# A change to a kernel

A Trainium2 kernel in raw Bass. Each change is traced through the code before it is run; then its result is given, and at the end why.

## The inputs

From the reference program:

~~~python
D_MODEL = 2048
BATCH = 1
SEQ = 512
DEPTH = 1
N_MIXERS = 3
HEAD_DIM = 64
N_HEADS = D_MODEL // HEAD_DIM
BRANCH = N_HEADS * HEAD_DIM
N_KV_A = N_HEADS // 8
KV_A = N_KV_A * HEAD_DIM
WINDOW = 128
BLOCK = 128
NORM_EPS = 1e-6
NEG = -1e30
A_COLS = BRANCH + 2 * KV_A + BRANCH
B_COLS = 4 * BRANCH
C_COLS = 4 * BRANCH + N_HEADS
DEPTH_2 = 2
MEM_TOKENS = 256
EPS = 1e-6
ROPE_THETA = 10000.0
Q_BLOCK = 128
MLA_HEADS = D_MODEL // 256
QK_NOPE_DIM = 128
QK_ROPE_DIM = 64
QK_HEAD_DIM = QK_NOPE_DIM + QK_ROPE_DIM
V_HEAD_DIM = 128
Q_LORA_RANK = D_MODEL // 4
KV_LORA_RANK = D_MODEL // 8
MLA_WIDTH = MLA_HEADS * V_HEAD_DIM
CONV_WIDTH = D_MODEL // 4
CONV_K = 3
MEM_HEADS = 4
MEM_HEAD_DIM = D_MODEL // 16
MEM_WIDTH = MEM_HEADS * MEM_HEAD_DIM
MIX_WIDTH = MLA_WIDTH + CONV_WIDTH + MEM_WIDTH
IN_SPLITS = (Q_LORA_RANK, KV_LORA_RANK, QK_ROPE_DIM, CONV_WIDTH, CONV_WIDTH, CONV_WIDTH, MEM_WIDTH, MIX_WIDTH)
_drawn_inputs = setup_inputs
def setup_inputs(seed=0):
    out = dict(first_inputs(seed))
    for name, value in second_inputs(seed + 1).items():
        if name != "x":
            out[name + "_2"] = value
    return out
def setup_inputs(seed=0):
    import zlib
    import numpy as np
    out = dict(_drawn_inputs(seed))
    spreads = {}
    factors = {'q_norm_g_2': 8.0, 'kv_norm_g_2': 8.0, 'mem_norm_g_2': 8.0, 'post_norm_g_2': 3.068}
    for name, (base, spread) in spreads.items():
        noise = np.random.default_rng([zlib.crc32(name.encode()), seed]).standard_normal(out[name].shape)
        drawn = base * np.exp(spread * noise) if base else spread * noise
        out[name] = __import__('jax').numpy.asarray(drawn.astype(out[name].dtype))
    for name, factor in factors.items():
        out[name] = (out[name] * factor).astype(out[name].dtype)
    return out
~~~

## The kernel

This version passes the check below. Parts that the changes do not touch are left out, as marked.

~~~python
def build(nc, xT, memT, mem, pos, gains, gain_row, sinks, consts, window, w1, w2, out):
    from contextlib import ExitStack
    import numpy as np
    import concourse.bass as bass
    from concourse import mybir
    F32, F32R, I32 = mybir.dt.float32, mybir.dt.float32r, mybir.dt.int32
    ACT = mybir.ActivationFunctionType
    ALU = mybir.AluOpType
    AX = mybir.AxisListType
    P = 128
    D, S, MEM = 2048, 512, 256
    KT, TB, MB = D // P, S // P, MEM // P
# ... lines 13 to 18 left out
    LAYERS, MLA, MH, CT = 2, 8, 4, 4
# ... lines 20 to 33 left out
    IDENT, ONES, SLOPE, FREQ, PHASE, SIGN, C_COLS = 0, 128, 256, 288, 289, 290, 291
# ... lines 35 to 46 left out
        memory = p // N2 + (p % N2 >= QL)
# ... lines 48 to 54 left out
    X_PARTS = (slice(0, 2), slice(2, 4), slice(4, 8), slice(8, 12), slice(12, 16))
    FIRST = (slice(0, 512), slice(512, 1024), slice(1024, 2048))
    POSTN, PREN, QN, KVN = 2, 3, 4, 5
    def norm_no(l, which):
        return l * 4 + which
    SQ_LAYER = KT + KT + QRT + KVRT
    QUADS, BLK = P // 32, 32
    SEEN = 2 * TB - 1
    T1 = QUADS * 2 * SEEN * BLK
    ODD = KT // 2
# ... lines 65 to 72 left out
    def sq_no(l, which):
        return l * SQ_LAYER + (0, KT, 2 * KT, 2 * KT + QRT, SQ_LAYER)[which - 2]
    def loads_of(l, w):
        slot = w % XR
        return slot, l * len(range(slot, ODD, XR)) + (w // XR + 1)
# ... lines 78 to 80 left out
        .rearrange("l p c -> p l c")
    ctx = ExitStack()
    with ctx:
        free = [(nc.sbuf_base + 63) // 64 * 64]
        def sb(name, cols, dt=F32, at=None):
            if at is None:
                at = free[0]
                free[0] += (cols * 4 + 63) // 64 * 64
            return nc.alloc_sbuf_tensor_at(name, [P, cols], dt, offset=at)
        raw = [sb(f"raw{s}", CW) for s in range(2)]
        hi = [sb(f"hi{s}", CW, F32R) for s in range(2)]
        lo = [sb(f"lo{s}", CW, F32R) for s in range(2)]
        h_hi, h_lo = sb("h_hi", KT * S, F32R), sb("h_lo", KT * S, F32R)
        g0 = free[0]
        g = sb("g", KT * S)
        m0 = free[0]
        m_hi, m_lo = sb("m_hi", KT * MEM, F32R), sb("m_lo", KT * MEM, F32R)
# ... lines 98 to 108 stand in the diff
        sqacc, sq = sb("sqacc", S), sb("sq", 2 * S)
# ... lines 110 to 116 stand in the diff
        win = sb("win", TB * 256, at=m1 + 12288)
        memrow1 = sb("memrow1", D, at=m1 + 2048)
        memrow0, sqx = sb("memrow0", D, at=a0 + 8192), sb("sqx", 4 * S, at=a0)
        kt = sb("kt", 2 * S, at=a0)
        x_rows, x_piece = sb("x_rows", TB * D, at=m0), [sb(f"x_piece{n}", 4 * S, at=a0 + 8192 * n) for n in range(2)]
        prob_m = sb("prob_m", TB * MEM, at=m0 + 12288)
        qn_lo, kn_lo = sb("qn_lo", S, F32R, at=m0 + 12288), sb("kn_lo", S, F32R, at=m0 + 14336)
        qn_hi, kn_hi = sb("qn_hi", S, F32R, at=m1), sb("kn_hi", S, F32R, at=m1 + 2048)
        pt2, pt2_low = sb("pt2", TB * S, at=m0 + 12288), sb("pt2_low", TB * S, F32R, at=m0 + 12288)
        l_lo = sb("l_lo", (QRT + KVRT) * S, F32R, at=m1 + 4096)
        kr_lo, rot = sb("kr_lo", S, F32R, at=a0), sb("rot", S, at=a0 + 2048)
        k_hi, k_lo = sb("k_hi", 640, F32R, at=a0), sb("k_lo", 640, F32R, at=a0 + 2560)
        vcur, q1 = sb("vcur", 512, at=a0 + 5120), sb("q1", 2 * S, F32R, at=a0 + 7168)
        k_lo_all = sb("k_lo_all", 2 * S, F32R, at=a0 + 11264)
        htmp, xr = sb("htmp", HT * S, at=m0 + 12288), sb("xr", 2 * XR * S, at=a0)
        u = sb("u", S + 2, at=a0 + 4096)
        qacc, rxx = sb("qacc", S, at=a0 + 4096), sb("rxx", S, at=m1)
        qm_hi, qm_lo = sb("qm_hi", S, F32R, at=m1), sb("qm_lo", S, F32R, at=m1 + 2048)
        mv, mk = sb("mv", MB * 512, at=a0 + 8192), sb("mk", MH * MEM, at=a0 + 12288)
        mv_lo, mk_lo = sb("mv_lo", MB * 512, F32R, at=a0 + 8192), sb("mk_lo", MH * MEM, F32R, at=a0 + 12288)
# ... lines 137 to 145 left out
        ident, ones = cst[:, IDENT:IDENT + P], cst[:, ONES:ONES + P]
        ms, r, nt, half = st[:, 0:4], st[:, 4:8], st[:, 8:12], st[:, 12:16]
        mx, nm, ls, es, rl = (st[:, 16 + 8 * i:24 + 8 * i] for i in range(5))
        ss, r_rows = st[:, 56:58], st[:, 58:62]
        ssq, tot = st[:, 80:96], st[:, 96:100]
        r_sq, r_scale, r_minus = (st[:, 64 + 4 * i:68 + 4 * i] for i in range(3))
        acc = [ctx.enter_context(nc.psum_tensor(f"acc{s}", [P, 512], F32)) for s in range(2)]
        ov = [ctx.enter_context(nc.psum_tensor(f"ov{s}", [P, 512], F32)) for s in range(2)]
        sc = ctx.enter_context(nc.psum_tensor("sc", [P, 2048], F32))
        def bank(b, n=512, off=0):
            return sc[:, 512 * b + off:512 * b + off + n]
        def tile(t, n=S):
            return slice(t * n, (t + 1) * n) if isinstance(t, int) else bass.ds(t * n, n)
        last_sums = [[bank(b) for b in range(TB)], (acc[0][:, :], ov[1][:, :], acc[1][:, :], ov[0][:, :])]
# ... lines 160 to 172 left out
        def sem(name):
            return ctx.enter_context(nc.semaphore(name))
# ... lines 175 to 187 left out
        x_squared, x_added = sem("x_squared"), sem("x_added")
        diag_done, r_done, norm_link, half_set = (sem(n) for n in ("diag_done", "r_done", "norm_link", "half_set"))
# ... lines 190 to 217 left out
        def _(sp):
# ... lines 219 to 223 left out
            def load_x(c):
                part = slice(X_PARTS[c].start * S, X_PARTS[c].stop * S)
                sp.dma_start(g[:, part], xT[:, part]).then_inc(x_in[c], 16)
# ... lines 227 to 239 left out
            sp.dma_start(cst[:, :], consts).then_inc(consts_in, 16)
# ... lines 241 to 320 left out
            for n in range(2 * TB):
                part = tile(n, D // 2)
                sp.wait_ge(row_ready, n + 1)
                sp.dma_start(out[:, part], g[:, part]).then_inc(out_stored, 16)
            sp.wait_ge(out_stored, 2 * TB * 16)
        @block.gpsimd
        def _(pool):
# ... lines 328 to 377 left out
            for l in range(LAYERS):
                pool.wait_ge(y_hi_done, l * KT + KT)
                settle()
                if l == 0:
                    pool.dma_start(posi[:, :], pos.partition_broadcast(P)).then_inc(pos_in, 16)
                pool.dma_start(area[:, :], memT).then_inc(memory_in, 16)
                add_squares(sqacc, sq_no(l, POSTN), KT)
                root(norm_no(l, POSTN))
                root(norm_no(l, PREN))
                add_squares(qacc, sq_no(l, QN), QRT)
                root(norm_no(l, QN))
                add_first_squares(qacc, sq_no(l, KVN))
                root(norm_no(l, KVN))
# ... lines 391 to 399 left out
            for b in range(TB):
                pool.wait_ge(ms_done, norm_no(LAYERS, POSTN) + b + 1)
                pool.tensor_tensor(r[:, b:b + 1], ms[:, b:b + 1], half[:, b:b + 1], ALU.pow).then_inc(rs_done, 1)
        @block.tensor
        def _(pe):
# ... lines 405 to 438 left out
            def features_first():
                c, d, lag = chunk1(0), chunk1(1), 4
                def wait_piece(ch, k):
                    for n, part in enumerate(FIRST[:2]):
                        if k * P == part.start:
# ... lines 444 to 486 left out
                ins.then_inc(chunk_done, 1)
            def rows_low_last(c, tiles, to, x_hi, x_lo, n, meanwhile):
                pe.wait_ge(hi_done, c.n + 1)
                cols = CW // tiles
                for low_ in range(2):
                    if low_:
                        pe.wait_ge(lo_done, c.n + 1)
                    for b in range(n // P):
                        for pause, other in meanwhile:
                            if (low_, b) == pause:
                                other()
                        for j in range(tiles):
                            w, x = tile(j, cols), slice(j * n + b * P, j * n + (b + 1) * P)
                            if low_:
                                ins = pe.matmul(to(b), x_hi[:, x], lo[c.slot][:, w], start=False, stop=False)
                            else:
# ... lines 503 to 521 stand in the diff
            rows(chunk1(3), KT // 2, KT // 2, lambda b: bank(b, 256), h_hi, h_lo, S, ((1, lambda: spread(0, ov[0][:, :])),))
            def scores_first(i):
                pe.wait_ge(q_split, i + 1)
                pe.wait_ge(kcur_done, i * 3 + 3)
                for b in range(TB):
                    for par in range(2):
                        to = bank(2 * par + b // 2, 256, b % 2 * 256)
                        q, k = tile(par * TB + b, P), slice(b * P, b * P + 256)
                        pe.matmul(to, q1[:, q], k_hi[:, k], start=True, stop=False)
                        ins = pe.matmul(to, q1[:, q], k_lo[:, k], start=False, stop=True)
                ins.then_inc(scores1, 1)
            def values_first(i):
                pe.wait_ge(pt1_in, i * (QUADS * 16) + QUADS * 16)
                pe.wait_ge(vcur_done, i * 2 + 2)
                pe.wait_ge(y1, i + 1)
                for kb in range(TB):
                    at, n = 2 * kb * BLK, (2 if kb < TB - 1 else 1) * BLK
                    for par, rows_ in enumerate(HALVES):
                        to = ov[par][rows_, kb * P:kb * P + QUADS * n].rearrange("p (b a i) -> p a b i", a=QUADS, i=BLK)
# ... lines 541 to 545 left out
            def pair(i, first):
                features(chunk1(PAIR1, i), h_hi, h_lo,
                         meanwhile=[(9, lambda: spread(1, ov[1][:, 0:MEM], MEM, zt))] if first else [])
# ... lines 549 to 591 left out
            for l in range(LAYERS):
                out_product(l)
                def memory_keys(c, to, pause=0, meanwhile=None):
                    ch = chunk2(l, MEMORY + KEYS[c])
                    pe.wait_ge(lo_done, ch.n + 1)
                    for k in range(KT):
                        if k == pause and meanwhile is not None:
                            meanwhile()
                        w, x = tile(k, P), tile(k, MEM)
                        ins = passes(to, hi[ch.slot][:, w], lo[ch.slot][:, w], m_hi[:, x], m_lo[:, x], k == 0, k == KT - 1)
                    ins.then_inc(chunk_done, 1)
                def memory_values(c):
                    ch = chunk2(l, MEMORY + VALUES[c])
                    first, last = VALUES[c] == min(VALUES), VALUES[c] == max(VALUES)
                    pe.wait_ge(lo_done, ch.n + 1)
                    for b in range(MB):
                        for j in range(MVT[c]):
                            k = sum(MVT[:c]) + j
                            w, x = tile(j), slice(k * MEM + b * P, k * MEM + (b + 1) * P)
                            ins = passes(bank(2 + b), hi[ch.slot][:, w], lo[ch.slot][:, w], m_hi[:, x], m_lo[:, x],
                                         first and j == 0, last and j == MVT[c] - 1, True)
                    ins.then_inc(chunk_done, 1)
# ... lines 614 to 620 stand in the diff
                memory_keys(2, bank(1, MEM))
                memory_values(4)
                memory_keys(3, bank(1, MEM, MEM))
                memory_values(0)
                features_behind_x(chunk2(l, QL), chunk2(l, QL + 1), l * KT)
                features_low_last(chunk2(l, QL + 2), h_hi, h_lo)
# ... lines 627 to 643 stand in the diff
                    pe.wait_ge(mkv_lo_done, l * 2 + 1)
                    for b in range(TB):
                        q, k = tile(b, P), tile(c, MEM)
                        ins = passes(bank(b, MEM), qm_hi[:, q], qm_lo[:, q], mk_hi[:, k], mk_lo[:, k], True, True)
                    ins.then_inc(scores_m, 1)
                def turn_mem(c):
                    pe.wait_ge(probs_m, l * MH + (c + 1))
                    for b in range(TB):
                        for k in range(MB):
                            ins = pe.transpose(bank(b, P, k * P), prob_m[:, b * MEM + k * P:b * MEM + (k + 1) * P], ident)
                    ins.then_inc(turned_m, 1)
                def values_mem(c):
                    pe.wait_ge(ptm_done, l * MH + (c + 1))
                    pe.wait_ge(om_done, l * MH + (c + 1))
                    pe.wait_ge(mkv_lo_done, l * 2 + 2)
                    for k in range(MB):
                        w = slice(k * 512 + c * P, k * 512 + (c + 1) * P)
                        ins = passes(ov[0][:, :], mv_hi[:, w], mv_lo[:, w], ptm_hi[:, tile(k)], ptm_lo[:, tile(k)],
# ... lines 662 to 672 left out
                def project(c, j):
# ... lines 674 to 676 left out
                    for k in range(KVRT):
                        ins = product(c, ov[1][:, :], UK[j] + k * P, tile(k), k == 0, k == KVRT - 1)
                    return ins
                def project_pair(c):
                    for k in range(QRT):
                        product(c, bank(0), k * QW[0] + P, tile(KVRT + k), k == 0, k == QRT - 1)
                    for b in range(TB):
                        for k in range(KVRT):
                            ins = product(c, bank(1 + b // 2, 2 * P, b % 2 * 2 * P), UV + k * 2 * P,
                                          slice(k * S + b * P, k * S + (b + 1) * P), k == 0, k == KVRT - 1, True)
                    return ins
                def scores_head(no, i, j):
                    pe.wait_ge(v_done, l * (MLA // 2) + (i + 1))
                    pe.wait_ge(qk_done, no)
                    for b in range(TB):
                        q = tile(b, P)
                        passes(bank(b), qn_hi[:, q], qn_lo[:, q], kn_hi[:, :], kn_lo[:, :], True, False)
                        pe.matmul(bank(b), qr[:, q], kr_hi[:, :], start=False, stop=False)
                        pe.matmul(bank(b), qr[:, q], kr_lo[:, :], start=False, stop=True).then_inc(scores2, 1)
                def values_head(no, i, j):
                    pe.wait_ge((v_first_lo, v_second_lo)[j], l * (MLA // 2) + (i + 1))
                    pe.wait_ge(y_a, no)
                    to = ov[0][:, :].rearrange("p (h b a i) -> p a h b i", h=2, b=2, a=QUADS)
                    for k in range(TB):
                        if k % 2 == 0:
                            pe.wait_ge(pt2_lo, (no - 1) * 2 + (k // 2 + 1))
                        high_, low_ = (x[:, :].rearrange("p (a h k b i) -> p k a h b i", a=QUADS, h=2, k=TB, b=2)[:, k] for x in (pt_hi, pt2_low))
                        ins = passes(to, v_hi[:, tile(k, P)], v_lo[j][:, tile(k, P)], high_, low_, k == 0, k == TB - 1)
# ... lines 705 to 784 left out
        def _(act):
            def split(c, width=CW):
# ... lines 787 to 789 left out
                act.activation(hi[c.slot][:, 0:width], raw[c.slot][:, 0:width], ACT.Copy).then_inc(hi_done, 1)
# ... lines 791 to 795 left out
            def y_hi_tile(t):
                act.activation(h_hi[:, tile(t)], g[:, tile(t)], ACT.Copy).then_inc(y_hi_done, 1)
            act.wait_ge(gains_in, 16)
            act.activation(r_rows[:, 0:1], gn[:, 0:1], ACT.Copy)
            def split_first(s, n):
                act.wait_ge((first_in[s] + loaded[s:s + 1])[n], 16)
                act.activation(hi[s][:, FIRST[n]], raw[s][:, FIRST[n]], ACT.Copy)\
                    .then_inc(hi_first[s] if n < 2 else hi_done, 1)
            def x_squares(*pairs):
                for w in pairs:
                    if w >= 2:
                        act.wait_ge(x_added, w - 1)
                    act.activation(sqx[:, tile(w % 2, 2 * S)], g[:, tile(w, 2 * S)], ACT.Square).then_inc(x_squared, 1)
            def x_hi(part):
                act.wait_ge(x_in[X_PARTS.index(part)], 16)
                for t in range(part.start, part.stop):
                    act.activation(h_hi[:, tile(t)], g[:, tile(t)], ACT.Copy, scale=gn[:, col(PRE1 + t)]).then_inc(h_hi_done, 1)
# ... lines 813 to 833 left out
            for c in range(2):
                act.wait_ge(evacuated[chunk1(c).slot], 2)
                for j in range(2):
                    for half_ in range(2):
                        ins = act.activation(k_hi_all[HALVES[half_], tile(2 * c + j)], kt[HALVES[j], tile(c)], ACT.Copy)
                ins.then_inc(k_hi_in, 1)
            multiplied(chunk1(3))
            for b in range(TB):
                ins = act.activation(vall[:, tile(b, 256)], bank(b, 256), ACT.Copy, scale=r_rows[:, b:b + 1])
            ins.then_inc(v_in, 1)
            def q_hi(i, qc):
                act.wait_ge(evacuated[qc.slot], qc.accs + 1)
                act.wait_ge(scores1, i + 1)
                for par, half_ in enumerate(HALVES):
                    ins = act.activation(q1[half_, tile(par)], qt[half_, :], ACT.Copy)
                ins.then_inc(q_hi_done, 1)
            def exps_first(i):
                for par in range(2):
                    act.wait_ge(shift1, i * 2 + (par + 1))
                    for n in range(par * TB, par * TB + TB):
                        act.activation(prob1[:, tile(n, 256)], prob1[:, tile(n, 256)], ACT.Exp,
                                       bias=nm[:, n:n + 1], accum_out=ls[:, n:n + 1])
                    act.activation(es[:, tile(par, TB)], es[:, tile(par, TB)], ACT.Exp).then_inc(exp1, 1)
            def tanh_first(i, zc, first=False):
                act.wait_ge(evacuated[zc.slot], zc.accs + 1)
                if not first:
                    act.wait_ge(sg_done, i)
                act.activation(tz, zt[:, :], ACT.Tanh, scale=0.5).then_inc(tanh1, 1)
            def pair(i, first):
                qc, zc = chunk1(PAIR1, i), chunk1(PAIR1 + 1, i)
                split(zc)
                q_hi(i, qc)
                split(chunk1(PAIR1 + 2, i))
                exps_first(i)
# ... lines 868 to 873 stand in the diff
            split(q_b)
            q_hi(A, q_a)
            split(z_a)
            exps_first(A)
            split(z_b)
            q_hi(B, q_b)
            exps_first(B)
            split(wo_first)
            tanh_first(A, z_a)
            def early_y_hi_tiles(gates):
                act.wait_ge(h_half_read, gates)
                for t in range(EARLY):
                    y_hi_tile(t)
            def y_hi_tiles(nxt, last_ready, weights_at=KT, weights=None):
                for t in range(EARLY, KT // 2):
                    y_hi_tile(t)
                split(nxt)
# ... lines 891 to 906 left out
            def output_tile(l, t, slot, c, nxt, width=CW):
# ... lines 908 to 910 left out
                square(acc[c.slot][:, :], t + sq_no(l, POSTN), slot)
                act.activation(g[:, tile(t)], acc[c.slot][:, :], ACT.Copy).then_inc(evacuated[c.slot], 1)
            def m_hi_pair(l, w):
                act.wait_ge(m_normed, l * KT + (w * 2 + 2))
                act.activation(m_hi[:, tile(w)], area[:, tile(w)], ACT.Copy).then_inc(m_hi_done, 1)
            def output(l):
# ... lines 917 to 923 left out
                m_hi_pair(l, ODD - 1)
# ... lines 925 to 929 left out
            for l in range(LAYERS):
                output(l)
                split(chunk2(l, MEMORY + 1), MW[1])
                act.wait_ge(m_done, l * ODD + ODD)
# ... lines 934 to 936 left out
                for t in range(KT):
# ... lines 938 to 943 left out
                    act.activation(h_hi[:, tile(t)], g[:, tile(t)], ACT.Copy, scale=gn[:, col(l * GN + (GL + PRE + t))])\
                        .then_inc(h_hi_done, 1)
                    if t % 2 == 1:
# ... lines 947 to 949 left out
                        if w + XR < ODD:
                            reload_residual(l, w + XR)
                    if t == FIRST_SQUARES[1] + 2:
                        for n in range(2):
                            square(g[:, tile(FIRST_SQUARES[n])], sq_no(l, PREN) + n, n)
                for w in STORE_LAST:
                    act.dma_start(residual[:, col(l + 1), tile(w, 2 * S)], g[:, tile(w, 2 * S)]).then_inc(stored, 16)
                def latent(p, t):
                    c = chunk2(l, p)
                    multiplied(c)
                    act.activation(g[:, tile(t)], acc[c.slot][:, :], ACT.Copy).then_inc(evacuated[c.slot], 1)
                def latent_square(t, which, j):
                    c = chunk2(l, QL + j) if which == QN else chunk2(l, KVL + j)
                    act.wait_ge(evacuated[c.slot], c.accs + 1)
                    square(g[:, tile(t)], sq_no(l, which) + j, j % 2)
                def memory_keys(half_, src):
                    act.activation(mk[:, tile(half_)], src, ACT.Copy).then_inc(mk_in, 1)
# ... lines 967 to 970 left out
                for n in range(2, KT):
                    square(g[:, tile(SQUARES[n])], sq_no(l, PREN) + n, n % 2)
                memory_keys(0, ov[1][:, :])
                memory_keys(1, bank(1))
                act.activation(mv[:, :], sc[:, 1024:2048], ACT.Copy)
                latent(QL + 2, MLA + KVRT + 2)
                split(chunk2(l, KVL))
                for j in range(3):
                    latent_square(MLA + KVRT + j, QN, j)
                latent(QL + 3, MLA + KVRT + 3)
                split(chunk2(l, KVL + 1))
                latent_square(MLA + KVRT + 3, QN, 3)
                act.wait_ge(stored, (l + 1) * 16 * len(STORE_LAST))
                act.wait_ge(r_done, norm_no(l, PREN) + 1)
                act.activation(r_h, bank(1), ACT.Copy).then_inc(r_x_in, 1)
                latent(KVL, MLA)
                latent_square(MLA, KVN, 0)
                split(chunk2(l, KPE))
                latent(KVL + 1, MLA + 1)
                latent_square(MLA + 1, KVN, 1)
                def latent_hi(t, slot, count):
                    act.wait_ge(lat_normed, count)
                    act.activation(m_hi[:, tile(t)], htmp[:, tile(slot)], ACT.Copy).then_inc(lat_hi_done, 1)
# ... lines 994 to 997 left out
                for n in range(2):
                    ins = act.activation(kr_hi[64 * n:64 * n + 64, :], rot[0:64, :], ACT.Copy)
# ... lines 1000 to 1007 left out
                def turned_mem(c):
                    act.wait_ge(turned_m, l * MH + (c + 1))
                    for b in range(TB):
                        act.activation(ptm_hi[:, :].rearrange("p (k q) -> p k q", k=MB)[:, :, tile(b, P)],
                                       bank(b, MEM).rearrange("p (k q) -> p k q", k=MB), ACT.Copy).then_inc(ptm_hi_done, 1)
                for raw_, hi_ in ((mk, mk_hi), (mv, mv_hi)):
                    act.activation(hi_[:, :], raw_[:, :], ACT.Copy).then_inc(mkv_hi_done, 1)
                for c in range(MH):
# ... lines 1016 to 1020 left out
                    act.activation(qm_hi[:, :], acc[ch.slot][:, :], ACT.Copy).then_inc(qm_hi_done, 1)
# ... lines 1022 to 1024 left out
                    for b in range(TB):
                        ins = act.activation(prob_m[:, tile(b, MEM)], bank(b, MEM), ACT.Exp, scale=r_scale[:, b:b + 1],
                                             bias=nm[:, b:b + 1], accum_out=ls[:, b:b + 1])
                    ins.then_inc(exp_m, 1)
                def pt_high(no):
                    act.wait_ge(pt2_in, no * (QUADS * 16))
                    for n in range(2):
                        act.activation(keys_half(pt_hi, n), keys_half(pt2, n), ACT.Copy).then_inc(pt2_hi, 1)
                def head(i, j, first=False, last=False):
                    no = l * MLA + (i * 2 + (j + 1))
                    hc, ga, gb = (chunk2(l, HEAD + 3 * j + n, i, 6) for n in range(3))
                    def rotated():
                        if j == 0:
                            act.wait_ge(rot_link, l * MLA + (i * 2 + 2))
                        act.activation(qr[HALVES[j], :], rot[HALVES[j], :], ACT.Copy).then_inc(qr_hi_done, 1)
# ... lines 1040 to 1048 left out
                    act.activation(kn_hi[:, :], ov[1][:, :], ACT.Copy)
                    act.activation(qn_hi[:, :], acc[hc.slot][:, :], ACT.Copy).then_inc(qk_hi_done, 1)
                    if j == 0:
# ... lines 1052 to 1054 left out
                        for to, n in ((v_hi, 0), (v_raw[0], 0), (v_raw[1], 1)):
                            ins = act.activation(to[:, :].rearrange("p (k d) -> p k d", k=TB), both[:, :, n, :], ACT.Copy)
                        ins.then_inc(v_done, 1)
                    else:
                        act.activation(v_hi[:, :], v_raw[1][:, :], ACT.Copy).then_inc(v_second_hi, 1)
# ... lines 1060 to 1064 left out
                    for b in range(TB):
                        act.wait_ge(shift2, (no - 1) * TB + (b + 1))
                        act.activation(prob2[:, tile(b)], bank(b), ACT.Exp, scale=MLA_SCALE,
# ... lines 1068 to 1101 left out
        def _(dve):
            def split(c, width=CW):
                dve.wait_ge(hi_done, c.n + 1)
                dve.tensor_tensor(lo[c.slot][:, 0:width], raw[c.slot][:, 0:width], hi[c.slot][:, 0:width].bitcast(F32),
                                  ALU.subtract).then_inc(lo_done, 1)
            class Links:
                def __init__(self, sem_, start):
                    self.sem, self.start, self.n = sem_, start, 0
                def then(self, ins):
                    self.n += 1
                    ins.then_inc(self.sem, 1)
                    dve.wait_ge(self.sem, self.start + self.n)
            def newton(no, link, n=TB):
                dve.wait_ge(rs_done, no + 1)
                link.then(dve.tensor_tensor(nt[:, 0:n], r[:, 0:n], r[:, 0:n], ALU.mult))
                link.then(dve.tensor_tensor(nt[:, 0:n], nt[:, 0:n], ms[:, 0:n], ALU.mult))
                link.then(dve.tensor_scalar(nt[:, 0:n], nt[:, 0:n], -0.5, 1.5, ALU.mult, ALU.add))
                link.then(dve.tensor_tensor(r[:, 0:n], r[:, 0:n], nt[:, 0:n], ALU.mult))
            def diagonal(n=TB, diag=dg):
# ... lines 1121 to 1130 stand in the diff
            def latent_norm(no, link, count, features_):
                dve.wait_ge(sums_done, count)
                link.then(dve.tensor_tensor(nt, ov[0][:, 0:TB], r_sq, ALU.mult))
# ... lines 1134 to 1142 stand in the diff
                dve.sem_inc(m, 1)
            dve.wait_ge(gains_in, 16)
            def split_first(s, n):
                if n < 2:
                    dve.wait_ge(hi_first[s], n + 1)
                else:
                    dve.wait_ge(hi_done, s + 1)
                part = FIRST[n]
                dve.tensor_tensor(lo[s][:, part], raw[s][:, part], hi[s][:, part].bitcast(F32),
                                  ALU.subtract).then_inc(lo_first[s] if n < 2 else lo_done, 1)
            def x_lo(part):
                for t in range(part.start, part.stop):
                    dve.wait_ge(h_hi_done, t + 1)
                    dve.scalar_tensor_tensor(h_lo[:, tile(t)], g[:, tile(t)], gn[:, col(PRE1 + t)], h_hi[:, tile(t)].bitcast(F32),
                                             ALU.mult, ALU.subtract).then_inc((h_even, h_odd)[t % 2], 1)
            def add_x_squares(pairs):
                for w in pairs:
                    dve.wait_ge(x_squared, w + 1)
                    if w > 1:
                        dve.wait_ge(x_added, w)
                    a = sqx[:, 0:2 * S] if w == 1 else sq[:, :]
                    dve.tensor_tensor(sq[:, :], a, sqx[:, tile(w % 2, 2 * S)], ALU.add).then_inc(x_added, 2 if w == 1 else 1)
# ... lines 1165 to 1178 left out
            dve.wait_ge(x_added, ODD)
            dve.tensor_tensor(sqacc[:, :], sq[:, 0:S], sq[:, S:2 * S], ALU.add).then_inc(x_added, 1)
            split(chunk1(3))
            dve.wait_ge(consts_in, 16)
            token_norm(0, Links(norm_link, 0), 1, D)
            dve.tensor_copy(r_rows, r)
            split(chunk1(PAIR1))
            dve.wait_ge(r_done, 1)
            dve.tensor_copy(r_x[:, :], ov[0][:, :]).then_inc(r_x_in, 1)
# ... lines 1188 to 1194 left out
            norm(1, Links(norm_link, 4), D, ss, MB, zt)
            for c in range(2):
                dve.wait_ge(k_hi_in, c + 1)
                for j, half_ in enumerate(HALVES):
                    ins = dve.tensor_tensor(k_lo_all[half_, tile(c)], kt[half_, tile(c)],
                                            k_hi_all[half_, tile(2 * c + j)].bitcast(F32), ALU.subtract)
                ins.then_inc(k_lo_in, 1)
            def softmax_front(i):
                dve.wait_ge(scores1, i + 2)
                for par in range(2):
                    link = Links(soft1_link, i * 12 + par * 3)
                    half_, part = tile(par, 1024), tile(par, TB)
                    sink = snk[:, col(i * 2 + par)]
                    link.then(dve.scalar_tensor_tensor(prob1[:, half_], win[:, :], cst[:, col(i * 2 + (SLOPE + par))], sc[:, half_],
                                                       ALU.mult, ALU.add))
                    link.then(dve.tensor_reduce(mx[:, part], prob1[:, half_].rearrange("p (n k) -> p n k", n=TB), AX.X, ALU.max))
                    link.then(dve.tensor_scalar(mx[:, part], mx[:, part], sink, None, ALU.max))
                    dve.tensor_scalar(es[:, part], mx[:, part], -1.0, sink, ALU.mult, ALU.add)
                    dve.tensor_scalar(nm[:, part], mx[:, part], -1.0, None, ALU.mult).then_inc(shift1, 1)
            def softmax_back(i):
                for par in range(2):
                    link = Links(soft1_link, i * 12 + (6 + par * 3))
                    part = tile(par, TB)
                    dve.wait_ge(exp1, i * 2 + (par + 1))
                    link.then(dve.tensor_tensor(ls[:, part], ls[:, part], es[:, part], ALU.add))
                    link.then(dve.reciprocal(rl[:, part], ls[:, part]))
# ... lines 1221 to 1228 left out
            def y_first(i):
                dve.wait_ge(values1, i + 2)
                dve.wait_ge(sg_done, i + 1)
                for par in range(2):
                    rows_ = slice(HD * par, HD * par + HD)
                    ins = dve.scalar_tensor_tensor(g[rows_, tile(i)], ov[par][rows_, :], 0.5, sg[rows_, :], ALU.mult, ALU.mult)
                ins.then_inc(y1, 1)
            def q(i, qc):
# ... lines 1237 to 1240 left out
                for par, half_ in enumerate(HALVES):
                    ins = dve.tensor_tensor(q1[HALVES[1 - par], tile(par)], qt[half_, :], q1[half_, tile(par)].bitcast(F32),
                                            ALU.subtract)
                ins.then_inc(q_split, 1)
            def gate_first(i, zc, meanwhile=None):
                dve.wait_ge(chunk_done, zc.n + 1)
                dve.tensor_tensor(zt[:, :], acc[zc.slot][:, :], r_x[:, :], ALU.mult).then_inc(evacuated[zc.slot], 1)
# ... lines 1248 to 1250 left out
                dve.scalar_tensor_tensor(sg, tz, 1.0, zt[:, :], ALU.add, ALU.mult).then_inc(sg_done, 1)
# ... lines 1252 to 1261 left out
            def y_lo_tile(t, count):
                dve.wait_ge(y_hi_done, count)
                dve.tensor_tensor(h_lo[:, tile(t)], g[:, tile(t)], h_hi[:, tile(t)].bitcast(F32),
                                  ALU.subtract).then_inc(y_done, 1)
# ... lines 1266 to 1298 left out
            def m_normed_pair(l, w):
                for n in range(2):
                    x = tile(w * 2 + n, MEM)
                    normed(area[:, x], area[:, x], gn[:, col(l * KT + (w * 2 + n) + MEMG)], r_mem[:, :]).then_inc(m_normed, 1)
            def m_lo_pair(l, w):
                dve.wait_ge(m_hi_done, l * ODD + (w + 1))
                dve.tensor_tensor(m_lo[:, tile(w)], area[:, tile(w)], m_hi[:, tile(w)].bitcast(F32),
                                  ALU.subtract).then_inc(m_done, 1)
            rope = Links(rope_link, 0)
            def angles():
                ang, kf, tmp = cs[:, :], zt[:, :], dg[:, :]
                dve.wait_ge(pos_in, 16)
                rope.then(dve.tensor_copy(ang, posi[:, :]))
                rope.then(dve.tensor_scalar(ang, ang, cst[:, FREQ:FREQ + 1], None, ALU.mult))
                rope.then(dve.tensor_scalar(turns[:, :], ang, 1 / TWO_PI, None, ALU.mult))
                rope.then(dve.tensor_copy(kf, turns[:, :]))
                for part in (TURN_A, TURN_B, TURN_C):
                    rope.then(dve.scalar_tensor_tensor(ang, kf, -part, ang, ALU.mult, ALU.add))
                rope.then(dve.tensor_scalar(ang, ang, cst[:, PHASE:PHASE + 1], None, ALU.add))
# ... lines 1318 to 1322 left out
            def output(l):
# ... lines 1324 to 1335 left out
                m_lo_pair(l, ODD - 2)
                m_lo_pair(l, ODD - 1)
                if l == 0:
                    dve.wait_ge(sin_done, 1)
                    rope.then(dve.tensor_scalar(cs[:, :], cs[:, :], cst[:, SIGN:SIGN + 1], None, ALU.mult))
                split(chunk2(l, MEMORY), MW[0])
            dve.wait_ge(r_mem_done, 1)
            def x_scaled(t, l):
                normed(g[:, tile(t)], g[:, tile(t)], gn[:, col(l * KT + (t + POST))], bank(0)).then_inc(scaled, 1)
            for l in range(LAYERS):
# ... lines 1346 to 1349 left out
                token_norm(norm_no(l, POSTN), norm_links(l, POSTN), l * 4 + 2, D)
                split(chunk2(l, MEMORY + 2), MW[2])
                dve.wait_ge(r_done, norm_no(l, POSTN) + 1)
# ... lines 1353 to 1357 left out
                def h_low(t):
                    dve.wait_ge(h_hi_done, l * KT + (KT + t + 1))
                    dve.scalar_tensor_tensor(h_lo[:, tile(t)], g[:, tile(t)], gn[:, col(l * GN + (GL + PRE + t))],
                                             h_hi[:, tile(t)].bitcast(F32), ALU.mult, ALU.subtract).then_inc(h_done, 1)
# ... lines 1362 to 1374 left out
                def add_square(n):
                    dve.wait_ge(squared, sq_no(l, PREN) + (n + 1))
                    dve.wait_ge(added, sq_no(l, PREN) + (n + 2))
                    dve.tensor_tensor(sqacc[:, :], sqacc[:, :], sq[:, tile(n % 2)], ALU.add).then_inc(added, 1)
                dve.wait_ge(squared, sq_no(l, PREN) + 2)
                dve.tensor_tensor(sqacc[:, :], sq[:, 0:S], sq[:, S:2 * S], ALU.add).then_inc(added, 2)
# ... lines 1381 to 1389 left out
                link = norm_links(l, PREN)
                token_norm(norm_no(l, PREN), link, l * 4 + 3, D)
# ... lines 1392 to 1396 left out
                def latents(first, tiles, gain, r_b, before):
                    for n in range(tiles):
# ... lines 1399 to 1404 left out
                        dve.tensor_tensor(l_lo[:, x], htmp[:, tile(n % 2)], m_hi[:, x].bitcast(F32),
                                          ALU.subtract).then_inc(lat_done, 1)
                latent_norm(norm_no(l, QN), norm_links(l, QN), l * 4 + 4, QRT * P)
                split(chunk2(l, KPE))
                split(chunk2(l, CONV))
                dve.wait_ge(r_done, norm_no(l, QN) + 1)
# ... lines 1411 to 1413 left out
                latents(KVRT, QRT, QG, bank(0), 0)
                kc = chunk2(l, KPE)
                link = Links(kr_link, l * 4)
# ... lines 1417 to 1424 left out
                for half_ in HALVES:
                    ins = dve.tensor_tensor(kr_lo[half_, :], rot[0:64, :], kr_hi[0:64, :].bitcast(F32), ALU.subtract)
                ins.then_inc(evacuated[kc.slot], 1)
                split(chunk2(l, CONV + 1))
                latent_norm(norm_no(l, KVN), norm_links(l, KVN), l * 4 + 5, KVRT * P)
# ... lines 1430 to 1434 left out
                with dve.Fori(0, CT // 2) as i:
                    for j in range(2):
                        gc, xi, gb = (chunk2(l, CONV + 3 * j + n, i, 6) for n in range(3))
                        link = Links(conv_link, l * (4 * CT) + (i * 8 + 4 * j))
# ... lines 1439 to 1455 left out
                dve.wait_ge(r_done, norm_no(l, KVN) + 1)
# ... lines 1457 to 1459 left out
                latents(0, KVRT, KVG, bank(1), QRT)
                banks = sc[:, :].rearrange("p (b n) -> p b n", b=TB)
                for n, (raw_, hi_, lo_) in enumerate(((mk, mk_hi, mk_lo), (mv, mv_hi, mv_lo))):
                    dve.wait_ge(mkv_hi_done, l * 2 + (n + 1))
                    dve.tensor_tensor(lo_[:, :], raw_[:, :], hi_[:, :].bitcast(F32), ALU.subtract).then_inc(mkv_lo_done, 1)
                def ptm_low(c):
                    for b in range(TB):
                        dve.wait_ge(ptm_hi_done, (l * MH + c) * TB + (b + 1))
                        to, hi_, src = (x.rearrange("p (k q) -> p k q", k=MB) for x in (ptm_lo[:, :], ptm_hi[:, :].bitcast(F32), bank(b, MEM)))
                        ins = dve.tensor_tensor(to[:, :, tile(b, P)], src, hi_[:, :, tile(b, P)], ALU.subtract)
                    ins.then_inc(ptm_done, 1)
                for c in range(MH):
                    no, ch = l * MH + (c + 1), chunk2(l, QM + c)
                    link = Links(soft_m_link, l * (2 * MH) + 2 * c)
                    def mem_out(c):
                        dve.wait_ge(values_m, l * MH + (c + 1))
                        dve.tensor_copy(g[:, tile(CT + c)], ov[0][:, :]).then_inc(om_done, 1)
# ... lines 1477 to 1480 left out
                    dve.tensor_tensor(qm_lo[:, :], acc[ch.slot][:, :], qm_hi[:, :].bitcast(F32), ALU.subtract)\
# ... lines 1482 to 1485 left out
                    link.then(dve.tensor_reduce(mx[:, 0:TB], banks[:, :, 0:MEM], AX.X, ALU.max))
# ... lines 1487 to 1491 left out
                    for b in range(TB):
                        ins = dve.tensor_scalar(prob_m[:, tile(b, MEM)], prob_m[:, tile(b, MEM)], rl[:, b:b + 1], None, ALU.mult)
                    ins.then_inc(probs_m, 1)
                def pt_low(no):
                    for n in range(2):
                        dve.wait_ge(pt2_hi, (no - 1) * 2 + (n + 1))
                        dve.tensor_tensor(keys_half(pt2_low, n), keys_half(pt2, n), keys_half(pt_hi, n).bitcast(F32), ALU.subtract)\
                            .then_inc(pt2_lo, 1)
                def y_head(no, t):
                    dve.wait_ge(values2, no + 1)
                    dve.scalar_tensor_tensor(g[:, tile(t)], ov[0][:, :], 0.5, sg, ALU.mult, ALU.mult).then_inc(y_a, 1)
# ... lines 1503 to 1510 left out
                def head(i, j, first=False, last=False):
# ... lines 1512 to 1514 left out
                    link = Links(soft2_link, (no - 1) * (3 * TB))
# ... lines 1516 to 1520 left out
                    if j == 0:
                        if not first:
                            dve.wait_ge(y_b, l * MLA + i * 2)
                        rotate_pair(bank(0), Links(rot_link, l * MLA + i * 2))
# ... lines 1525 to 1527 left out
                    dve.tensor_tensor(kn_lo[:, :], ov[1][:, :], kn_hi[:, :].bitcast(F32), ALU.subtract)
                    dve.tensor_tensor(qn_lo[:, :], acc[hc.slot][:, :], qn_hi[:, :].bitcast(F32), ALU.subtract)\
                        .then_inc(evacuated[hc.slot], 1)
                    dve.wait_ge(qr_hi_done, no)
                    dve.tensor_tensor(qr[HALVES[1 - j], :], rot[HALVES[j], :], qr[HALVES[j], :].bitcast(F32), ALU.subtract)\
                        .then_inc(qk_done, 1)
                    if j == 0:
                        dve.wait_ge(v_done, l * (MLA // 2) + (i + 1))
                        dve.tensor_tensor(v_lo[0][:, :], v_raw[0][:, :], v_hi[:, :].bitcast(F32), ALU.subtract)\
                            .then_inc(v_first_lo, 1)
                    else:
                        dve.wait_ge(v_second_hi, l * (MLA // 2) + (i + 1))
                        dve.tensor_tensor(v_lo[1][:, :], v_raw[1][:, :], v_hi[:, :].bitcast(F32), ALU.subtract)\
# ... lines 1541 to 1549 left out
                    def shift(b):
                        one = slice(b, b + 1)
                        dve.wait_ge(scores2, (no - 1) * TB + (b + 1))
                        link.then(dve.tensor_reduce(mx[:, one], bank(b), AX.X, ALU.max))
                        dve.tensor_scalar(nm[:, one], mx[:, one], -MLA_SCALE, None, ALU.mult).then_inc(shift2, 1)
                    def scale(b):
                        one, pr = slice(b, b + 1), prob2[:, tile(b)]
                        dve.wait_ge(exp2, (no - 1) * TB + (b + 1))
                        link.then(dve.reciprocal(rl[:, one], ls[:, one]))
                        link.then(dve.tensor_scalar(pr, pr, rl[:, one], None, ALU.mult))
# ... lines 1560 to 1608 left out
            def scale_rows(cg, b):
                dve.wait_ge(row_squared, cg * TB + b + 1)
                part = row_part(b, cg)
                dve.tensor_tensor(g[:, part], last_at(cg, b), post_row[cg][:, :], ALU.mult).then_inc(row_scaled, 1)
# ... lines 1613 to 1623 left out
            link = Links(row_link, 0)
            for b in range(TB):
                no, one = norm_no(LAYERS, POSTN) + b, slice(b, b + 1)
                dve.wait_ge(row_squared, (CG - 1) * TB + b + 1)
                link.then(dve.tensor_reduce(tot[:, one], ssq[:, b * CG:(b + 1) * CG], AX.X, ALU.add))
                dve.tensor_scalar(ms[:, one], tot[:, one], 1.0 / D, EPS, ALU.mult, ALU.add).then_inc(ms_done, 1)
                scale_rows(CG - 1, b)
                dve.wait_ge(rs_done, no + 1)
                link.then(dve.scalar_tensor_tensor(nt[:, one], r[:, one], r[:, one], ms[:, one], ALU.mult, ALU.mult))
                link.then(dve.tensor_scalar(nt[:, one], nt[:, one], -0.5, 1.5, ALU.mult, ALU.add))
                link.then(dve.tensor_tensor(r[:, one], r[:, one], nt[:, one], ALU.mult))
                dve.wait_ge(row_scaled, (CG - 1) * TB + b + 1)
                for n in range(2):
                    part = tile(2 * b + n, D // 2)
                    dve.scalar_tensor_tensor(g[:, part], g[:, part], r[:, one], x_rows[:, part], ALU.mult, ALU.add)\
                        .then_inc(row_ready, 1)
def kernel(**inputs):
# ... lines 1641 to 1644 left out
    P, D, S, MEM, KT = 128, 2048, 512, 256, 16
# ... lines 1646 to 1670 left out
        mv, at = a["w_mv_2"][l].reshape(KT, P, 512).transpose(1, 0, 2), 0
# ... lines 1672 to 1675 left out
        memory = [values[1], keys[0], values[2], keys[1], values[3], keys[2], values[4], keys[3], values[0]]
# ... lines 1677 to 1704 left out
    consts = np.concatenate([
        np.eye(P, dtype=np.float32), np.ones((P, P), np.float32), np.broadcast_to(slopes, (P, 32)),
# ... lines 1707 to 1728 left out
~~~

## The check

Each version is built for the chip and then run in the instruction-level simulator with its race detector on. The run must end, and the outputs must be finite and agree with the reference within bounds. A version can fail by a data race, a semaphore race, a deadlock, NaN or inf, wrong values, a read of memory that it has not written, or a refusal by the build. The simulator fills memory that was never written with NaN and refuses most reads of bytes that still belong to an earlier tile. The race detector takes semaphore waits and drains, with what follows from them, as order. Queue order serves between TensorE's matmuls and transposes, except in the row-tile case below; on another engine it does not order a compute instruction's write after an earlier compute instruction's read, whatever the distance. It also counts as data races, when nothing orders them, two engines on one PSUM bank and 32-partition quadrant, reads included; two matmuls from different row tiles of one tiling mode into one bank and quadrant; and two Pool instructions in which different Q7 cores both read or both write the same 16 partitions, the cores being counted from each operand's start partition. A wait on an engine's compute instruction covers its earlier compute instructions. Most reads of SBUF or PSUM bytes last written under another tensor's name are refused, padding included.

## Change 1, to the kernel above

~~~diff
--- before.py
+++ after.py
@@ -98,11 +98,13 @@
         m1 = m0 + 4 * KT * MEM
         a0 = free[0]
         area = sb("area", 4096)
-        cst = sb("cst", C_COLS)
+        c0 = free[0]
+        cst, ones_r = sb("cst", C_COLS), sb("ones_r", P, F32R, at=c0 + 4 * ONES)
         gn = sb("gn", GL + LAYERS * GN)
         snk = sb("snk", 2 * PAIRS)
         cs = sb("cs", S)
-        zt, posi = sb("zt", S, at=free[0]), sb("posi", S, I32, at=free[0])
+        zt0 = free[0]
+        zt, posi = sb("zt", S, at=zt0), sb("posi", S, I32, at=zt0)
         kr_hi = sb("kr_hi", S, F32R)
         r_mem = sb("r_mem", MEM)
         qr = sb("qr", S, F32R, at=free[0])
@@ -110,7 +112,9 @@
         turns = sb("turns", S, I32, at=free[0])
         dg = sb("dg", S)
         r_x, qt, r_h = sqacc, dg, g[:, (KT - 1) * S:KT * S]
-        st = sb("st", 104)
+        s0 = free[0]
+        st, r_hi = sb("st", 104), sb("r_hi", TB, F32R)
+        dg_hi, dg_lo = sb("dg_hi", S, F32R, at=s0 - 4 * S), sb("dg_lo", S, F32R, at=zt0)
         post_row = (cs, zt, dg, sqacc)
         prob1, pt1 = sb("prob1", 2048, at=m0), sb("pt1", 2048, at=m0 + 8192)
         k_hi_all, vall = sb("k_hi_all", KVH * S, F32R, at=m1), sb("vall", TB * 256, at=m1 + 8192)
@@ -503,19 +507,23 @@
                                 pe.matmul(to(b), x_hi[:, x], hi[c.slot][:, w], start=j == 0, stop=False)
                                 pe.matmul(to(b), x_lo[:, x], hi[c.slot][:, w], start=False, stop=False)
                 ins.then_inc(chunk_done, 1)
-            def sums(count_on, squares, of=sqacc):
+            def sums(count_on, squares, of=sqacc, one=ones_r[:, 0:1].bitcast(F32)):
                 pe.wait_ge(count_on, squares)
                 for b in range(TB):
-                    ins = pe.matmul(ov[0][:, b:b + 1], of[:, tile(b, P)], ones[:, 0:1], start=True, stop=True)
+                    ins = pe.matmul(ov[0][:, b:b + 1], of[:, tile(b, P)], one, start=True, stop=True)
                 ins.then_inc(sums_done, 1)
             def spread(no, to, n=S, diag=dg):
                 pe.wait_ge(diag_done, no + 1)
                 pe.matmul(to, ones, diag[:, 0:n], start=True, stop=True).then_inc(r_done, 1)
             for s in pe_from_one:
                 pe.sem_inc(s, 1)
+            def spread_parts(no, to):
+                pe.wait_ge(diag_done, no + 1)
+                pe.matmul(to, ones_r[:, :], dg_hi[:, :], start=True, stop=False)
+                pe.matmul(to, ones_r[:, :], dg_lo[:, :], start=False, stop=True).then_inc(r_done, 1)
             def first_sums():
                 pe.wait_ge(consts_in, 16)
-                sums(x_added, ODD + 1)
+                sums(x_added, ODD + 1, one=ones[:, 0:1])
             features_first()
             rows_low_last(chunk1(2), KT // 2, lambda b: bank(b, 256), h_hi, h_lo, S,
                           (((1, 1), first_sums),))
@@ -614,7 +622,7 @@
                 pe.wait_ge(m_done, l * ODD + ODD)
                 memory_values(1)
                 sums(added, sq_no(l, PREN) + 2)
-                memory_keys(0, ov[1][:, 0:MEM], 12, lambda: spread(norm_no(l, POSTN), bank(0)))
+                memory_keys(0, ov[1][:, 0:MEM], 12, lambda: spread_parts(norm_no(l, POSTN), bank(0)))
                 memory_values(2)
                 memory_keys(1, ov[1][:, MEM:2 * MEM])
                 memory_values(3)
@@ -627,17 +635,17 @@
                 features(chunk2(l, QL + 3), h_hi, h_lo, meanwhile=[(12, lambda: sums(added, sq_no(l, QN) + 2))])
                 def spread_prenorm():
                     pe.wait_ge(mk_in, l * 2 + 2)
-                    spread(norm_no(l, PREN), bank(1))
+                    spread_parts(norm_no(l, PREN), bank(1))
                 features(chunk2(l, KVL), h_hi, h_lo, meanwhile=[(8, spread_prenorm)])
                 sums(added, sq_no(l, KVN) + 2, qacc)
                 features(chunk2(l, KVL + 1), h_hi, h_lo)
-                spread(norm_no(l, QN), bank(0))
+                spread_parts(norm_no(l, QN), bank(0))
                 features(chunk2(l, KPE), h_hi, h_lo)
                 sums(added, sq_no(l, KVN) + (KVRT + 2), qacc)
                 with pe.Fori(0, CT // 2) as i:
                     for j in range(6):
                         features(chunk2(l, CONV + j, i, 6), h_hi, h_lo)
-                spread(norm_no(l, KVN), bank(1))
+                spread_parts(norm_no(l, KVN), bank(1))
                 def scores_mem(c):
                     ch = chunk2(l, QM + c)
                     pe.wait_ge(evacuated[ch.slot], ch.accs + 1)
@@ -868,6 +876,7 @@
                 tanh_first(i, zc, first)
             pair(0, True)
             act.wait_ge(r_done, 2)
+            act.activation(ones_r[:, :], ones, ACT.Copy)
             act.activation(r_mem[:, :], ov[1][:, 0:MEM], ACT.Copy).then_inc(r_mem_done, 1)
             with act.Fori(1, A) as i:
                 pair(i, False)
@@ -1121,10 +1130,20 @@
                 for b in range(n):
                     ins = dve.tensor_scalar(diag[:, tile(b, P)], ident, r[:, b:b + 1], None, ALU.mult)
                 ins.then_inc(diag_done, 1)
+            def diagonals(link):
+                link.then(dve.tensor_copy(r_hi[:, :], r))
+                link.then(dve.tensor_tensor(nt, r, r_hi[:, :].bitcast(F32), ALU.subtract))
+                for diag, part in ((dg_hi, r_hi[:, :].bitcast(F32)), (dg_lo, nt)):
+                    for b in range(TB):
+                        ins = dve.tensor_scalar(diag[:, tile(b, P)], ident, part[:, b:b + 1], None, ALU.mult)
+                ins.then_inc(diag_done, 1)
             def norm(no, link, features_, sums_, n=TB, diag=dg):
                 dve.tensor_scalar(ms[:, 0:n], sums_, 1.0 / features_, EPS, ALU.mult, ALU.add).then_inc(ms_done, 1)
                 newton(no, link, n)
-                diagonal(n, diag)
+                if no < 2:
+                    diagonal(n, diag)
+                else:
+                    diagonals(link)
             def token_norm(no, link, count, features_):
                 dve.wait_ge(sums_done, count)
                 norm(no, link, features_, ov[0][:, 0:TB])
@@ -1134,9 +1153,9 @@
                 dve.tensor_scalar(ms, nt, 1.0 / features_, EPS, ALU.mult, ALU.add).then_inc(ms_done, 1)
                 newton(no, link)
                 link.then(dve.tensor_tensor(r, r, r_rows, ALU.mult))
-                diagonal()
+                diagonals(link)
             def norm_links(l, which):
-                return Links(norm_link, l * 21 + (8, 12, 17, 23, 29)[which - 2])
+                return Links(norm_link, l * 29 + (8, 14, 21, 29)[which - 2])
             def normed(to, src, gain, r_b):
                 return dve.scalar_tensor_tensor(to, src, gain, r_b, ALU.mult, ALU.mult)
             for m in dve_from_one:
~~~

### Trace

1. Hunks in order.
   - Allocation: `ones_r` (F32R, P columns) lies at `c0 + 4 * ONES`, over `cst` columns 128–255. `zt0` names the address of `zt` and `posi`.
   - `r_hi` is a new [P,4] F32R tensor after `st`. `dg_hi` is placed at `s0 - 4 * S` and `dg_lo` at `zt0`.
   - PE: `sums` takes `one`, by default `ones_r` bitcast to F32. `spread_parts` does two F32R matmuls. `first_sums` keeps `ones`.
   - The four spreads in the layer loop (POSTN, PREN, QN, KVN) become `spread_parts`, into `bank(0)` or `bank(1)`.
   - ACT: a copy of `ones` into `ones_r` after `r_done >= 2`.
   - DVE: `diagonals` replaces `diagonal` for norms 2 and up and for the latents. `norm_links` gets new offsets.

2. Does a late read of `ones` meet bytes renamed `ones_r`? Printed readers of `ones` are `first_sums`, `spread(0, ...)` in `rows(chunk1(3), ...)` and `spread(1, ...)` in the first pair. The second of those spreads brings `r_done` to 2, and `act.wait_ge(r_done, 2)` stands right before the copy. All three reads are therefore over. The bytes written are columns 128..255; `SLOPE` begins at 256 and `ident` ends at 127, so the other constants keep the name `cst`. The source was loaded before this, since PE waited `consts_in` before it could raise `r_done`.

3. Is `ones_r` written before its first PE read? The first such read is `sums(...)` in the layer loop, after ACT's `hi_done` of much later chunks has been needed for the weight splits. A wait on an ACT compute instruction covers earlier ACT compute instructions, so the copy is ordered. Its value of 1.0 is exact in F32R.

4. Semaphore counts on `norm_link`. Norms 0 and 1 use `diagonal` and give 4 + 4 = 8. Old offsets 8, 12, 17, 23, with 21 per layer, show 4, 5, 6, 6 links. `diagonals` adds two to each: 6, 7, 8, 8. The new starts are 8, 14, 21, 29, and 29 + 8 = 37 = 8 + 29. The layer stride `l * 29` agrees. The fifth link of PREN sits among left-out lines. The removed fifth tuple entry has no printed user.

5. WAR on `nt`: the `dg_lo` products read `nt`, and `latent_norm` writes `nt` first. Before KVN, DVE has passed `dve.wait_ge(r_done, norm_no(l, QN) + 1)`, which PE raises only after `diag_done`, so the products are complete. Before QN, the remaining PREN link (left-out lines) would cover it; that part cannot be read here. In `newton` the wait on `rs_done` follows `ms_done`, a later DVE instruction than the reads, which also covers them against `newton`'s own writes of `nt`, though not against `latent_norm`'s first. Within `diagonals`, both producers are linked before their consumers.

6. `spread_parts`: it is the only writer of its bank at that point, `start=True` on the first matmul and accumulation on the second, both from the same full row tile. By the Trainium skill's PSUM page the first clears the written bits and the second adds. Hi plus lo keeps the scale near fp32. `r_done` rises on the second matmul, so a waiter sees both.

7. Addresses of the overlays. `dg` is 512 × 4 = 2048 bytes, the last allocation before `s0`, so `s0 - 4 * S` is exactly `dg`. Growth is 64 bytes for `r_hi`. What lies at `zt0`? In `sb`, `free[0]` advances only under `if at is None`. `zt0 = free[0]`, then `zt` and `posi` are both made with `at=zt0`, so `free[0]` does not move. The next line, directly after in the hunk, is `kr_hi = sb("kr_hi", S, F32R)` with no `at`. It therefore gets `at = free[0] = zt0`. `zt`, `posi`, `kr_hi` and now `dg_lo` share the same 2048 bytes per partition.

8. Are `dg_lo` and `kr_hi` live at the same time? In layer 0, the lives of `dg_lo` are the POSTN, PREN, QN and KVN norms. DVE program order in the layer: `latent_norm(norm_no(l, QN), ...)`, wait for its `r_done`, `latents(KVRT, QRT, ...)`, the KPE rotation, `kr_lo[half_, :] = rot - kr_hi`, `evacuated`, `split(chunk2(l, CONV + 1))`, then `latent_norm(norm_no(l, KVN), ...)`.
   - ACT writes `kr_hi[64 * n:64 * n + 64, :]` for n = 0, 1, all 128 partitions and all 512 columns, from `rot`. It must land before the `kr_lo` subtraction, which reads it.
   - Then KVN's `latent_norm` ends in `diagonals(link)`, whose second part loops b = 0..3 and writes `dg_lo[:, tile(b, P)]`, columns 0–511: every byte of `kr_hi`.

9. Is `kr_hi` read afterwards? `scores_head` issues `pe.matmul(bank(b), qr[:, q], kr_hi[:, :], start=False, stop=False)` for every head. It waits `qk_done`, which DVE raises in `head`, after the KVN norm in DVE order. So the first head of layer 0 reads `kr_hi` only after the overwrite. Could ACT write `kr_hi` again between? The only printed write is the loop over n after the latents; lines 1000–1007 are left out, but `kr_lo` has already been derived from that one write, and no printed semaphore serves a second. Before the change, KVN's diagonal went to `dg` alone and `zt0` was untouched from the rotation to the heads. The suspicion does not close: the read finds bytes last written as `dg_lo`.

10. Does anything fail sooner? QN's `dg_lo` is read by PE before `r_done`, which DVE awaits before the rotation that feeds ACT's write, so that overwrite is ordered. ACT's `kr_hi` write precedes the KVN write through the wait before `kr_lo`; DVE's own read of `kr_hi` is followed by linked instructions before `dg_lo` is written. The overlay is therefore well ordered, and no race appears first in printed lines. POSTN and PREN of layer 0 write `dg_lo` before `kr_hi` exists, over `zt`/`posi` after the angles are used; the `zt` row load at the very end is in left-out lines.

11. Weighing: links, ones and PSUM use hold. The overlay of `dg_lo` on `kr_hi` is certain on every schedule: the first `scores_head` of layer 0 should be refused as a read of bytes written under another name. Without the refusal the rotary scores would be wrong values, which ranks behind. The forecast is a refused read of another tensor's data.

Verdict before the run: it reads memory that it has not written, or goes out of bounds (chance of passing: 4 in 100).

### Result

The version read memory that it had not written, or went out of bounds.

~~~text
RuntimeError: Attempt to read data for sbuf tensor kr_hi_68 (id: 25) accessed memory that's potentially conflicting with
  - dg_lo_78 (line 89, 
~~~

## Trying a fix

Steps 7 to 9 found it: `kr_hi_68` in the message is the head operand, and `dg_lo_78` the overlay at `zt0` that the KVN norm writes; the rest is cut. `dg_lo` needs bytes idle through all four norms; those of `sqacc` are, once `sums` has read them.

~~~diff
--- before.py
+++ after.py
@@ -115,5 +115,5 @@
         s0 = free[0]
         st, r_hi = sb("st", 104), sb("r_hi", TB, F32R)
-        dg_hi, dg_lo = sb("dg_hi", S, F32R, at=s0 - 4 * S), sb("dg_lo", S, F32R, at=zt0)
+        dg_hi, dg_lo = sb("dg_hi", S, F32R, at=s0 - 4 * S), sb("dg_lo", S, F32R, at=s0 - 16 * S)
         post_row = (cs, zt, dg, sqacc)
         prob1, pt1 = sb("prob1", 2048, at=m0), sb("pt1", 2048, at=m0 + 8192)
~~~

Below `s0` lie `dg`, `sq` and `sqacc`, 16 * S bytes, so `dg_lo` lands exactly on `sqacc`. Each norm writes it after `sums_done`; DVE passes `r_done` before `sqacc` takes the PREN squares and before the rotation that releases `qr`. No space is added. The risk is a left-out use of `sqacc`, above all in the convolution loop, which runs before the KVN spread. That looks unlikely, as does a second hidden fault. Chance of passing: 82 in 100.

The patched version passed the check.

The run confirms that `sqacc`'s bytes can hold `dg_lo`: the refused read is gone and no second fault shows. The patched version was not run on a chip. The patch cures the fault, since `kr_hi` keeps its data, and it adds no wait and gives up no part of the change. That the convolution loop leaves `sqacc` alone rested on left-out lines; the pass bears it out for the simulator.

## Why change 1 failed

The rule comes from the check's statement: most reads of SBUF or PSUM bytes last written under another tensor's name are refused, here the matmul's read of `kr_hi`. Before the change KVN's `diagonal()` wrote `dg` alone, so nothing touched `zt0` between the rotation and the heads. By the code a chip would be harmed too (not run), multiplying `qr` by a diagonal of residues.

The trace in hindsight. The forecast was right, for the right cause. Steps 7, 8 and 9 decided it, and they hold. Recounted: links 6, 7, 8, 8 sum to 29, and `r_hi` pads to 64 bytes. Step 4 took PREN's fifth link from the old offsets, its line being left out. Step 5 left the cover of `nt` before QN to a left-out line, but printed lines give it: QN's `latent_norm` waits for `sums_done` at `l * 4 + 4`, and PE issues those sums after the PREN spread, which waited for `diag_done`. Step 6's claim of sole use of the bank rests partly on left-out lines. The result settles step 9's doubt about a second `kr_hi` write in lines left out: none saved the version. The patched version's pass, with the same link counts and `ones_r`, supports steps 2 to 4 in the simulator.

To carry over. When a new buffer is overlaid on an address taken from the allocator's cursor, find every tensor on those bytes, above all a later one without `at` that begins there, and check that no write of the overlay falls between a write of that tensor's data and its last read.
